# A change to a kernel

A Trainium2 kernel in Tile. Each change is traced through the code before it is run; then its result is given, and at the end why.

## The inputs

From the reference program:

~~~python
D_MODEL = 2048
BATCH = 1
SEQ = 256
DEPTH = 2
N_A = DEPTH // 2
N_B = DEPTH - N_A
N_HEADS = 16
HEAD_DIM = D_MODEL // N_HEADS
CONV_WIDTH = 3
D_FF = 4 * D_MODEL
BLOCK_Q = 128
NORM_EPS = 1e-6
kernel_name = "yoco_shortconv_stickbreaking_sandwich"
_drawn_inputs = setup_inputs
def setup_inputs(seed: int = 0) -> dict:
    key = jax.random.key(seed)
    ks = jax.random.split(key, 16)
    D = D_MODEL
    f32 = jnp.float32
    def nrm(k, shape, fan_in):
        return jax.random.normal(k, shape, f32) * (fan_in ** -0.5)
    def gain(k, shape):
        return 1.0 + 0.02 * jax.random.normal(k, shape, f32)
    return {
        "x": jax.random.normal(ks[0], (BATCH, SEQ, D), f32),
        "a_w_in": nrm(ks[1], (N_A, D, 3 * D), D),
        "a_conv_w": nrm(ks[2], (N_A, CONV_WIDTH, D), CONV_WIDTH),
        "a_w_out": nrm(ks[3], (N_A, D, D), D),
        "kv_norm_g": gain(ks[4], (D,)),
        "w_kv": nrm(ks[5], (D, 2 * D), D),
        "b_w_q": nrm(ks[6], (N_B, D, D), D),
        "b_w_o": nrm(ks[7], (N_B, D, D), D),
        "mix_pre_g": gain(ks[8], (DEPTH, D)),
        "mix_post_g": gain(ks[9], (DEPTH, D)),
        "mlp_pre_g": gain(ks[10], (DEPTH, D)),
        "mlp_post_g": gain(ks[11], (DEPTH, D)),
        "mlp_w_up": nrm(ks[12], (DEPTH, D, D_FF), D),
        "mlp_w_down": nrm(ks[13], (DEPTH, D_FF, D), D_FF),
    }
def setup_inputs(seed=0):
    import zlib
    import numpy as np
    out = dict(_drawn_inputs(seed))
    spreads = {}
    factors = {'kv_norm_g': 17.354, 'mix_post_g': 2.961, 'mlp_pre_g': 3.238, 'mlp_post_g': 3.686}
    for name, (base, spread) in spreads.items():
        noise = np.random.default_rng([zlib.crc32(name.encode()), seed]).standard_normal(out[name].shape)
        drawn = base * np.exp(spread * noise) if base else spread * noise
        out[name] = __import__('jax').numpy.asarray(drawn.astype(out[name].dtype))
    for name, factor in factors.items():
        out[name] = (out[name] * factor).astype(out[name].dtype)
    return out
~~~

## The kernel

This version passes the check below. Parts that the changes do not touch are left out, as marked.

~~~python
import numpy as np
import concourse.bass as bass
import concourse.tile as tile
from concourse import mybir
from concourse._compat import with_exitstack
F32 = mybir.dt.float32
F32R = mybir.dt.float32r
AF = mybir.ActivationFunctionType
ALU = mybir.AluOpType
P = 128
D = 2048
T = 256
NB = T // P
KD = D // P
FF = 4 * D
NH = 16
EPS = 1e-6
LEAD = 6
CH = 8
CW = CH * P
HALF = CW // 2
EDGE = 4
FIRST = 2
QUARTERS = FF // D
PAIRS = KD // 2
SLOTS = {"raw": 6, "rt": 2, "r2": 2, "hi": 6, "lo": 5, "x8": 8, "x4": 8, "c2": 12}
DMA_US = 0.0034
PROD = 0.681
LATER = 14.0
TABLES = {AF.Sqrt: "sqrt_and_others", AF.Exp: "exp_and_others", AF.Ln: "natural_log"}
IN_N = [j * KD + i for i in range(KD) for j in range(3)]
IN_ORDER = [(k, n) for k in range(KD) for n in IN_N[:LEAD]] + [(k, n) for n in IN_N[LEAD:] for k in range(KD)]
G_MIX0, G_KV, G_MIX1, G_C0, G_C1, G_C2, G_MLP0, G_MLP1 = range(8)
NG = 8
B_POST0, B_MPOST0, B_POST1, B_MPOST1 = range(4)
class Buf:
    def __init__(self, cls, shape, dt, name, bank=None):
        self.cls, self.shape, self.dt, self.name, self.bank = cls, shape, dt, name, bank
        self.slot = self.tile = self.home = self.closed = None
        self.writes, self.reads, self.users, self.owner = [], [], [], None
    def col(self, a=0, b=None):
        b = self.shape[1] if b is None else b
        return View(self, [(a, b)], lambda t: t[:, a:b])
    def view(self, spans, ap):
        return View(self, spans, ap)
class View:
    def __init__(self, buf, spans, ap):
        self.buf, self.spans, self.ap = buf, spans, ap
    def w(self):
        return self.ap(self.buf.tile)
    def r(self):
        t = self.ap(self.buf.tile)
        return t.bitcast(F32) if self.buf.dt == F32R else t
    def as3(self, pattern, **sizes):
        return View(self.buf, self.spans, lambda t: self.ap(t).rearrange(pattern, **sizes))
    def bc(self, n):
        return View(self.buf, self.spans, lambda t: self.ap(t).unsqueeze(1).to_broadcast([P, n, self.spans[0][1] - self.spans[0][0]]))
    def on(self, f):
        return View(self.buf, self.spans, lambda t: f(self.ap(t)))
class Task:
    __slots__ = (
        "eng", "dur", "fn", "preds", "succs", "left", "est", "deadline", "allocs", "frees", "start", "end",
        "seq", "kb", "table", "side", "due", "ideal", "begun", "heirs",
    )
class Plan:
    SEM = 0.18
    OVERLAP = {"DVE": 0.08, "ACT": 0.09}
    def __init__(self, slots):
        self.slots = slots
        self.tasks = []
        self.clock = 0.0
        self.banks = [None] * 8
        self.fifo = {c: [] for c in slots}
    def task(self, eng, dur, fn, reads=(), writes=(), side=False, soon=None, kb=0.0, table=None, own=(), after=()):
        t = Task()
        t.eng, t.dur, t.fn, t.seq = eng, dur, fn, len(self.tasks)
        t.begun, t.heirs = set(), []
        t.preds, t.succs, t.allocs, t.kb, t.table, t.side = set(after), [], [], kb, table, side
        t.due = self.clock + soon if soon is not None else None
        t.ideal = self.clock
        t.start = t.end = None
        for v in reads:
            b = v.buf
            for a, z, w in b.writes:
                if any(a < q and p < z for p, q in v.spans):
                    t.preds.add(w)
            if not b.home:
                b.reads += [(p, q, t) for p, q in v.spans]
            b.users.append(t)
        for b in own:
            self._own(b, t)
        for v in writes:
            b = v.buf
            if b.home and b.name == "dump":
                continue
            if b.owner is None:
                self._own(b, t)
            else:
                for p, q in v.spans:
                    for a, z, w in b.writes + b.reads:
                        if a < q and p < z:
                            t.preds.add(w)
            for p, q in v.spans:
                b.writes = [e for e in b.writes if not (p <= e[0] and e[1] <= q)]
                b.reads = [e for e in b.reads if not (p <= e[0] and e[1] <= q)]
                b.writes.append((p, q, t))
            b.users.append(t)
        for v in (*reads, *writes):
            assert not v.buf.closed, v.buf.name
            if v.buf.owner.__class__ is Task:
                t.begun.add(v.buf.owner)
        t.preds.discard(t)
        t.begun -= t.preds
        t.begun.discard(t)
        for p in t.preds:
            p.succs.append(t)
        for p in t.begun:
            p.heirs.append(t)
        self.tasks.append(t)
        if eng == "PE":
            self.clock += dur
        return t
    def _own(self, b, t):
        b.owner = t
        t.allocs.append(b)
        if b.bank is not None:
            old = self.banks[b.bank]
            if old is not None:
                t.preds.update(old.users)
                old.closed = True
            self.banks[b.bank] = b
        elif b.cls is not None:
            self.fifo[b.cls].append(b)
    def place(self):
        tasks, sem = self.tasks, self.SEM
        for t in reversed(tasks):
            d = t.ideal if t.eng == "PE" and not t.side else (t.due if t.due is not None else t.ideal + 25.0)
            for s in t.succs:
                d = min(d, s.deadline - t.dur - sem)
            t.deadline = d
            t.left = len(t.preds) + len(t.begun)
            t.est = 0.0
        free = {c: [(0.0, i) for i in range(n)] for c, n in self.slots.items()}
        live = {}
# ... lines 145 to 147 left out
        turn = {c: 0 for c in self.slots}
        ready = {e: [] for e in ("PE", "DVE", "ACT", "SP", "POOL")}
        main = [t for t in tasks if t.eng == "PE" and not t.side]
        nxt = 0
        avail = {e: 0.0 for e in ready}
# ... lines 153 to 175 left out
        def free_to_go(x):
            lst = ready[x.eng]
            i = len(lst)
            if x.eng == "SP":
                i = 0
                while i < len(lst) and lst[i].deadline <= x.deadline:
                    i += 1
            lst.insert(i, x)
        while done < len(tasks):
# ... lines 185 to 233 left out
            for b in t.allocs:
                if b.bank is None and b.cls is not None:
                    free[b.cls].sort()
                    _, b.slot = free[b.cls].pop(0)
# ... lines 238 to 240 left out
            for x in t.succs:
                x.left -= 1
                lat = sem if x.eng != e or t.kb else 0.0
                if x.eng == "PE" and x.side:
                    lat += 0.35
                x.est = max(x.est, t.end + lat)
# ... lines 247 to 253 left out
            for b in t.frees:
                live[b] -= 1
                last_use[b] = max(last_use.get(b, 0.0), t.end)
                if not live[b] and b.bank is None and b.cls is not None:
                    free[b.cls].append((last_use[b] + sem, b.slot))
                    free[b.cls].sort()
        self.order = sorted(order, key=lambda t: (t.start, t.seq))
        self.span = max(t.end for t in tasks)
    def settle(self):
        for t in self.tasks:
            t.frees = []
        seen = set()
        for t in self.tasks:
            for b in t.allocs:
                if b in seen:
                    continue
                seen.add(b)
                for u in set(b.users):
                    u.frees.append(b)
def seven(stage, i, q, j):
    if stage == "up":
        return UP_SEVEN if (q, j) != (0, 0) else ()
    if stage == "dn":
        return DN_SEVEN if (q, j) != (QUARTERS - 1, 1) else ()
    return ()
UP_SEVEN = (0, 1, 2)
DN_SEVEN = (0, 1, 2, 4)
SUMS_BY_DMA = ()
@with_exitstack
def trunk(ctx, tc, x, xT, vecs, rows, ws, hs, out):
    nc = tc.nc
    ctx.enter_context(tc.manual_schedule(engines=None))
    const = ctx.enter_context(tc.tile_pool(name="const", bufs=1))
    pages = ctx.enter_context(tc.tile_pool(name="pages", bufs=1))
    psum = ctx.enter_context(tc.tile_pool(name="ps", bufs=1, space=bass.MemoryType.PSUM))
    plan = Plan(SLOTS)
    def home(shape, dt, name):
        b = Buf(None, shape, dt, name)
        b.home = True
        b.tile = const.tile(shape, dt, name=name)
        return b
    def page(cls, shape, dt, name):
        return Buf(cls, shape, dt, name)
    def bank(i, name):
        return Buf("ps", [P, 512], F32, name, bank=i)
    gv = home([P, NG, KD], F32, "gv")
    eps = home([P, 1], F32, "eps")
    mean = home([P, P], F32, "mean")
    ones = home([P, P], F32, "ones")
    later = home([P, P], F32, "later")
    causal = home([P, P], F32, "causal")
    ident = home([P, P], F32, "ident")
    later_r = home([P, P], F32R, "later_r")
    ones_r = home([P, P], F32R, "ones_r")
    dump = home([P, 512], F32, "dump")
    stats = home([P, 256], F32, "stats")
    stats.home = False
    stats.owner = True
    used = [0]
    def g(i, k):
        return gv.view([(i * KD + k, i * KD + k + 1)], lambda t: t[:, i, k : k + 1])
    def small(n=1):
        a = used[0]
        used[0] += n
        return stats.col(a, a + n)
    def sub(v, a, b):
        lo = v.spans[0][0]
        return v.buf.col(lo + a, lo + b)
    def width(v):
        return sum(z - a for a, z in v.spans)
    def val(s):
        return s.r() if isinstance(s, View) else s
    def vs(*xs):
        return [x for x in xs if isinstance(x, View)]
    def dve(n, two=True):
        return 0.147 + (0.00105 if two else 0.00055) * n
    def act(out_, in_, func, scale=1.0, bias=0.0, accum=None, **kw):
        n = width(out_)
        dur = 0.155 + 0.000885 * n + (0.13 if isinstance(scale, View) else 0.0) + (0.19 if accum is not None else 0.0)
        def fn():
            more = {"accum_out": accum.w()} if accum is not None else {}
            if bias.__class__ is not float or bias:
                more["bias"] = val(bias)
            nc.scalar.activation(out_.w(), in_.r(), func, scale=val(scale), **more)
        return plan.task(
            "ACT", dur, fn, vs(in_, scale, bias), vs(out_, accum), table=TABLES.get(func), **kw
        )
    def tt(out_, a, b, op, **kw):
        return plan.task(
            "DVE", dve(width(out_)), lambda: nc.vector.tensor_tensor(out_.w(), a.r(), b.r(), op=op),
            [a, b], [out_], **kw
        )
    def stt(out_, a, s, b, op0, op1, **kw):
        return plan.task(
            "DVE", dve(width(out_)) + 0.06,
            lambda: nc.vector.scalar_tensor_tensor(out_.w(), a.r(), val(s), b.r(), op0=op0, op1=op1),
            vs(a, s, b), [out_], **kw
        )
    def ts(out_, a, s0, s1, op0, op1=None, **kw):
        def fn():
            more = {"op1": op1} if op1 is not None else {}
            nc.vector.tensor_scalar(out_.w(), a.r(), val(s0), val(s1), op0=op0, **more)
        return plan.task("DVE", dve(width(out_), False), fn, vs(a, s0, s1), [out_], **kw)
    def copy(out_, a, **kw):
        return plan.task("DVE", dve(width(out_), False), lambda: nc.vector.tensor_copy(out_.w(), a.r()), [a], [out_], **kw)
    def recip(v, **kw):
        return plan.task("DVE", 0.2, lambda: nc.vector.reciprocal(v.w(), v.r()), [v], [v], **kw)
    def load(out_, src, **kw):
        return plan.task("SP", 0.06, lambda: nc.sync.dma_start(out_.w(), src), [], [out_], kb=width(out_) * 0.5, **kw)
    def load_add(out_, src, **kw):
        return plan.task(
            "POOL", 1.2, lambda: nc.gpsimd.dma_start(out_.w(), src, accum_op=ALU.add), [out_], [out_],
            kb=width(out_), **kw
        )
    def store(dst, v, **kw):
        return plan.task("SP", 0.06, lambda: nc.sync.dma_start(dst, v.r()), [v], [], kb=width(v) * 0.5, **kw)
    def mm(out_, lhsT, rhs, dur, start=True, stop=True, side=False, skip=False, **kw):
        return plan.task(
            "PE", dur,
            lambda: nc.tensor.matmul(out_.w(), lhsT.w(), rhs.w(), start=start, stop=stop, skip_group_check=skip),
            [lhsT, rhs] + ([] if start else [out_]), [out_], side=side, **kw
        )
    def transposes(tos, srcs):
        def fn():
            for j, (to, src) in enumerate(zip(tos, srcs)):
                nc.tensor.matmul(
                    to.w(), src.r(), ident.tile[:], is_transpose=True, start=j == 0, stop=True, skip_group_check=True
                )
        return plan.task("PE", 0.109 * len(tos), fn, srcs + [ident.col()], tos, side=True)
    def transposed(to, src):
        transposes([to.col(j * P, (j + 1) * P) for j in range(4)], [sub(src, j * P, (j + 1) * P) for j in range(4)])
    def once(eng, dur, fn, writes, reads=()):
        return plan.task(eng, dur, fn, reads, writes)
    plan.task("ACT", 0.1, lambda: nc.scalar.dma_start(gv.tile[:], vecs.rearrange("p (g k) -> p g k", g=NG)), [], [gv.view([(0, NG * KD)], None)])
    plan.task("ACT", 0.05, lambda: None, table=TABLES[AF.Sqrt])
    once("DVE", 0.1, lambda: nc.vector.memset(eps.tile[:], EPS), [eps.col()])
    once("DVE", 0.2, lambda: nc.vector.memset(mean.tile[:], 1.0 / D), [mean.col()])
    once("DVE", 0.2, lambda: nc.vector.memset(ones.tile[:], 1.0), [ones.col()])
    def selected(b, pattern, op, multiplier):
        once("POOL", 0.5, lambda: nc.gpsimd.affine_select(
            out=b.tile[:], in_=ones.tile[:], pattern=[[pattern, P]], compare_op=op,
            fill=0.0, base=0, channel_multiplier=multiplier,
        ), [b.col()], [ones.col()])
    selected(later, -1, ALU.is_gt, 1)
    selected(causal, 1, ALU.is_gt, -1)
    selected(ident, 1, ALU.is_equal, -1)
    def masks():
        once("DVE", 0.2, lambda: nc.vector.tensor_copy(later_r.tile[:], later.tile[:]), [later_r.col()], [later.col()])
        once("DVE", 0.2, lambda: nc.vector.tensor_copy(ones_r.tile[:], ones.tile[:]), [ones_r.col()], [ones.col()])
    def lower(lo, raw, hi, gain=None):
        if gain is None:
            tt(lo, raw, hi, ALU.subtract)
        else:
            stt(lo, raw, gain, hi, ALU.mult, ALU.subtract)
    def raw_page(name):
        return page("raw", [P, CW], F32, name)
    def split(raw, name, a=0, b=CW, parts=1, gains=None):
        hi, lo = page("hi", [P, CW], F32R, "h" + name), page("lo", [P, CW], F32R, "l" + name)
        n = (b - a) // parts
        for j in range(parts):
            c = (a + j * n, a + (j + 1) * n)
            gain = gains[j] if gains else None
            act(hi.col(*c), raw.col(*c), AF.Copy, scale=1.0 if gain is None else gain)
            lower(lo.col(*c), raw.col(*c), hi.col(*c), gain)
        return hi, lo
    def chunk(w, c, name, parts=1, gains=None):
        raw = raw_page("r" + name)
        n = CW // 2 if parts == 4 else CW
        for a in range(0, CW, n):
            load(raw.col(a, a + n), w[c, :, a : a + n])
        return split(raw, name, parts=parts, gains=gains)
    def operand(name):
        return page("x8", [P, 4, 2, NB, P], F32R, name)
    def at4(k, i, b=0):
        return ((k * 2 + i) * NB + b) * P
    def blk(X, k, i, b):
        o = at4(k % 4, i, b)
        return X[k // 4].view([(o, o + P)], lambda t: t[:, k % 4, i, b, :])
    def both(X, k, i):
        o = at4(k % 4, i)
        return X[k // 4].view([(o, o + NB * P)], lambda t: t[:, k % 4, i, :, :])
    def piece(X, c, i, b):
        return X[c].view([(at4(k, i, b), at4(k, i, b) + P) for k in range(4)], lambda t: t[:, :, i, b, :])
    FORM = {"s2": 0, "s4": 1, "s3": 2, "s1": 3}
    def form(XS, j, i, f):
        o = (i * 4 + FORM[f]) * P
        return XS[j].view([(o, o + P)], lambda t: t[:, i, FORM[f], :])
    def make_forms(XS, pairs, r0, r1, name):
        lo, n = pairs[0] % 2, len(pairs)
        def part(r, k):
            return r.view(
                [((lo + p) * 2 * P + k * P, (lo + p) * 2 * P + (k + 1) * P) for p in range(n)],
                lambda t: t.rearrange("p (q k t) -> p q k t", k=2, t=P)[:, lo : lo + n, k, :],
            )
# ... lines 448 to 452 left out
        for j in pairs:
            XS[j] = page("x4", [P, 2, 4, P], F32R, f"{name}{j}")
            for r, f in ((r0, 0), (r1, 2)):
                src = r.col(j % 2 * 2 * P, (j % 2 + 1) * 2 * P).as3("p (k t) -> p k t", k=2)
# ... lines 457 to 462 left out
    def product(ps, xh, xl, hi, lo, first, last, skip):
        def fn():
            for j, (a, w) in enumerate(((xh, hi), (xh, lo), (xl, hi))):
                nc.tensor.matmul(
                    ps.w(), a.w(), w.w(), start=first and j == 0, stop=last and j == 2, skip_group_check=skip
                )
        plan.task("PE", PROD, fn, [xh, xl, hi, lo] + ([] if first else [ps]), [ps])
    class Group:
        def __init__(self, name, w, base, n, X, banks, evict, ks=1, gains=None, XS=None, sevens=(), seeds=None, qbanks=None, start=None):
            self.name, self.w, self.base, self.n, self.X, self.banks, self.evict = name, w, base, n, X, banks, evict
            self.ks, self.gains, self.XS, self.sevens, self.seeds, self.qbanks = ks, gains, XS, sevens, seeds, qbanks
            self.start = start
            self.ps, self.begun, self.split = {}, set(), {}
        def acc(self, b, c):
            if (b, c) not in self.ps:
                self.ps[b, c] = bank(self.banks[b][c], f"acc{b}{c}")
                if self.seeds is not None:
                    act(self.ps[b, c].col(), self.seeds[b][c], AF.Copy)
                    self.begun.add((b, c))
            return self.ps[b, c]
        def first(self, key):
            if key in self.begun:
                return False
            self.begun.add(key)
            return True
        def parts(self, i):
            if i not in self.split:
                gains = self.gains(i) if self.gains else None
                self.split[i] = chunk(self.w, self.base + i, f"{self.name}{i}", parts=len(gains) if gains else 1, gains=gains)
            return self.split[i]
        def half(self, b, c, i, last):
            hi, lo = self.parts(i)
            ps = self.acc(b, c)
            for k in range(self.ks):
                a = (k if self.ks == 2 else c) * HALF
                kk = i * self.ks + k
                product(
                    ps.col(), blk(self.X, kk, 0, b), blk(self.X, kk, 1, b), hi.col(a, a + HALF), lo.col(a, a + HALF),
                    self.first((b, c)), last and k == self.ks - 1, self.seeds is not None or bool(self.sevens),
                )
        def unit(self, b, i, last=False):
            for c in range(len(self.banks[b])):
                self.half(b, c, i, last)
# ... lines 506 to 533 left out
            def part(z):
                r, h = at[z]
                if r not in done:
                    done[r] = split(r, f"{name}{len(done)}", 0, r.shape[1])
                hi, lo = done[r]
                return hi.col(h * HALF, (h + 1) * HALF), lo.col(h * HALF, (h + 1) * HALF)
            X, k = self.X, 2 * j
            def a(b, q):
                return blk(X, k + q, 0, b), blk(X, k + q, 1, b)
            def s(f):
                return form(self.XS, j, 0, f), form(self.XS, j, 1, f)
            def q(i):
                if i not in self.qs:
                    self.qs[i] = bank(self.qbanks[i], f"q{i}")
                return self.qs[i].col()
            def prod(ps, key, xs, z):
                hi, lo = part(z)
                product(ps, *xs, hi, lo, self.first(key), last, True)
# ... lines 552 to 566 left out
        def mixed(self):
# ... lines 568 to 575 left out
            for j in order:
# ... lines 577 to 580 left out
                else:
                    for k in (2 * j, 2 * j + 1):
                        for b in range(NB):
                            self.unit(b, k, j == ends and k % 2 == 1)
            self.finals()
        def combine(self):
            q = self.qs
            c2 = [page("c2", [P, 512], F32, f"q{z}") for z in range(4)]
            q1, v, v5, w5 = self.sums = [z.col() for z in c2]
            act(q1, q[1].col(), AF.Copy, soon=1.0)
            tt(v, q[6].col(), q1, ALU.subtract, soon=2.0)
            tt(v5, v, q[5].col(), ALU.add, soon=3.0)
            tt(v, v, q[7].col(), ALU.add, soon=4.0)
            tt(w5, v, q[5].col(), ALU.add, soon=5.0)
        def finals(self):
            q1, w, v5, w5 = self.sums
            for (b, c), s, op in (((0, 0), q1, ALU.add), ((1, 0), w, ALU.subtract), ((0, 1), v5, ALU.add), ((1, 1), w5, ALU.add)):
                self.evict(b, c, self.ps.pop((b, c)).col(), s, op)
        def finish(self, b, c):
            self.evict(b, c, self.ps.pop((b, c)).col())
        def whole(self):
            if self.start:
                self.start()
            if self.sevens:
                self.mixed()
                return
            for i in range(self.n):
                for b in range(NB):
                    self.unit(b, i, i == self.n - 1)
            for b, c in self.order_out():
                self.finish(b, c)
        def order_out(self):
            return [(b, c) for c in range(len(self.banks[0])) for b in range(NB)]
# ... lines 614 to 629 left out
        return order
    def run(groups, enter=False, leave=False):
        units = [(gr, i) for gr in groups for i in range(gr.n)] if (enter or leave) else []
        if not units:
            for gr in groups:
                gr.whole()
            return
        first, last = EDGE if enter else 0, len(units) - (EDGE if leave else 0)
        for b in range(NB):
            for gr, i in units[:first]:
                gr.unit(b, i)
        for gr, i in units[first:last]:
            if i == 0 and gr.start is not None:
                gr.start()
            for b in range(NB):
                gr.unit(b, i, i == gr.n - 1)
            if i == gr.n - 1:
                for b, c in gr.order_out():
                    gr.finish(b, c)
        if leave:
            gr = groups[-1]
            for c in range(2):
                for i in range(gr.n - EDGE, gr.n):
                    gr.half(0, c, i, i == gr.n - 1)
                gr.finish(0, c)
            for i in range(gr.n - EDGE, gr.n):
                gr.unit(1, i, i == gr.n - 1)
            for c in range(2):
                gr.finish(1, c)
    def rows512(ap, b, c):
        return ap[b * P : (b + 1) * P, c * 512 : (c + 1) * 512]
    class Norms:
        def __init__(self, name, post, src, dst, gain=None, tbanks=(0, 1), sevens=(), last=False, then=None):
            self.name, self.src, self.dst, self.gain, self.tbanks, self.sevens, self.last = name, src, dst, gain, tbanks, sevens, last
            self.post_row, self.turn, self.then = post, 0, then
            self.ss = [small(4) for _ in range(NB)]
            self.bias = [small() for _ in range(NB)]
            self.r = [small() for _ in range(NB)]
            self.sq = [small(4) for _ in range(NB)]
            self.hs = [small() for _ in range(NB)]
            self.mg = [[None] * 4 for _ in range(NB)]
            self.X, self.XS, self.raw, self.tr = [None] * 4, {}, {}, {}
            self.h = None
        def prepare(self):
            self.gpost = [page("x4", [P, CW], F32, "gpost") for _ in range(2)]
            for z, t in enumerate(self.gpost):
                load(t.col(), rows[self.post_row][:, z * CW : (z + 1) * CW])
            self.h = [[page("x4", [P, CW], F32, f"hh{b}{z}") for z in range(2)] for b in range(NB)]
            for b in range(NB):
                for z, t in enumerate(self.h[b]):
                    load(t.col(), self.src[b * P : (b + 1) * P, z * CW : (z + 1) * CW])
        def cols(self, t, c):
            return t[c // 2].col(c % 2 * 512, (c % 2 + 1) * 512)
        def post(self, b, c, ps, scale=None):
            mg = self.mg[b][c] = page("c2", [P, 512], F32, "mg")
            act(dump.col(), ps, AF.Square, scale=1.0 if scale is None else scale, accum=sub(self.ss[b], c, c + 1), soon=1.0)
            gp = self.cols(self.gpost, c)
            if scale is None:
                tt(mg.col(), ps, gp, ALU.mult, soon=1.0)
            else:
                stt(mg.col(), ps, scale, gp, ALU.mult, ALU.mult, soon=1.0)
            if c == 2:
                t, s = self.bias[b], self.ss[b]
                tt(t, sub(s, 0, 1), sub(s, 1, 2), ALU.add)
                tt(t, t, sub(s, 2, 3), ALU.add)
                ts(t, t, 1.0 / D, EPS, ALU.mult, ALU.add)
            if c == 3:
                self.finish(b)
        def finish(self, b):
            r = self.r[b]
            act(r, sub(self.ss[b], 3, 4), AF.Sqrt, bias=self.bias[b], scale=1.0 / D)
            recip(r)
            for c in range(4):
                h = self.cols(self.h[b], c)
                stt(h, self.mg[b][c].col(), r, h, ALU.mult, ALU.add, soon=2.0 + c)
                if self.last:
                    store(rows512(self.dst, b, c), h, soon=3.0 + c)
                else:
                    self.enter(b, c, h)
            if not self.last:
                for z, t in enumerate(self.h[b]):
                    store(self.dst[b * P : (b + 1) * P, z * CW : (z + 1) * CW], t.col(), soon=25.0)
                self.squares(b)
                if b == NB - 1:
                    for c in sorted({j // 2 for j in self.sevens}):
                        make_forms(self.XS, [j for j in self.sevens if j // 2 == c], self.raw[0, c], self.raw[1, c], "us")
        def enter(self, b, c, h):
            if self.X[c] is None:
                self.X[c] = operand(f"u{c}")
            if any(j // 2 == c for j in self.sevens):
                self.raw[b, c] = page("c2", [P, 512], F32, "uraw")
            def new():
                self.turn += 1
                return bank(self.tbanks[(self.turn - 1) % (len(self.tbanks) if b else 2)], "tr")
            def turned(k, src, bs):
                wide = len(bs) == NB
                hi, lw = [both(self.X, k, i) if wide else blk(self.X, k, i, bs[0]) for i in range(2)]
                src = src.as3("p (b t) -> p b t", b=NB) if wide else src
                gain = g(self.gain, k)
                act(hi, src, AF.Copy, scale=gain)
                stt(lw, src, gain, hi, ALU.mult, ALU.subtract)
            def raw(k, src, b):
                if (b, c) in self.raw and k // 2 in self.sevens:
                    act(self.raw[b, c].col(k % 4 * P, (k % 4 + 1) * P), src, AF.Copy, scale=g(self.gain, k), soon=20.0)
            ks = range(4 * c, 4 * c + 4)
            if c == 0 or self.gain is None:
                ps = new()
                transposes([ps.col(j * P, (j + 1) * P) for j in range(4)], [sub(h, j * P, (j + 1) * P) for j in range(4)])
                if self.gain is None:
                    src = ps.col().as3("p (k t) -> p k t", k=4)
# ... lines 740 to 752 left out
            for z in range(2):
                transposes(
                    [pss[z].col((m * NB + e) * P, (m * NB + e + 1) * P) for m in range(2) for e in range(NB)],
                    [sub((self.wait[c], h)[e], (2 * z + m) * P, (2 * z + m + 1) * P) for m in range(2) for e in range(NB)],
                )
                for m in range(2):
# ... lines 759 to 763 left out
        def squares(self, b):
            s = self.sq[b]
            for c in range(4):
                act(dump.col(), self.cols(self.h[b], c), AF.Square, accum=sub(s, c, c + 1), soon=25.0)
            tt(sub(s, 0, 2), sub(s, 0, 2), sub(s, 2, 4), ALU.add)
            tt(sub(s, 0, 1), sub(s, 0, 1), sub(s, 1, 2), ALU.add)
            r = self.hs[b]
            if self.gain is None:
                act(r, sub(s, 0, 1), AF.Sqrt, bias=eps.col(), scale=1.0 / D)
                recip(r)
            else:
                ts(r, sub(s, 0, 1), 1.0 / D, EPS, ALU.mult, ALU.add)
                recip(r)
    def convolution():
        rot = {"i": -1}
        def next_bank(name):
            rot["i"] += 1
            return bank(rot["i"] % 8, name)
        stores = [page("x4", [P, CW], F32, f"tmp{z}") for z in range(5)]
        def ring(places):
            at = {"i": -1}
            def take():
                at["i"] += 1
                return places[at["i"] % len(places)]
            return take
        quarter = [stores[z].col(q * T, (q + 1) * T) for z in range(4) for q in range(4)]
        vplaces = [stores[4].col(z * (T + 2), (z + 1) * (T + 2)) for z in range(2)]
        sums, halves, convs, vring = ring(quarter[:8]), ring(quarter[8:11]), ring(quarter[11:13]), ring(vplaces)
        rstd, rstd2 = quarter[13], quarter[14]
        u = [operand(f"u{c}") for c in range(4)]
        acc = page("c2", [P, 2 * T], F32, "sumsq")
        xpair, wsplit = {}, {}
        w = ws["in"]
        def load_x(q):
            if q < KD // 2:
                xpair[q] = page("c2", [P, 2 * T], F32, "x")
                load(xpair[q].col(), xT[:, q * 2 * T : (q + 1) * 2 * T])
        at_tile = {kn: i for i, kn in enumerate(IN_ORDER)}
        def mms(tiles):
            for part in range(2):
                for ps, k, n in tiles:
# ... lines 805 to 812 left out
                    if part == 0:
                        mm(ps.col(), wv, xs, 0.231, start=k == 0, stop=False)
                    else:
                        mm(ps.col(0, T), wv, xh, 0.12, start=False, stop=k == KD - 1)
        def combined(ps):
            b = halves()
            act(b, ps.view([(0, 2 * T)], lambda t: t[:, T : 2 * T]), AF.Copy, soon=2.0)
            s = sums()
            tt(s, ps.col(0, T), b, ALU.add, soon=3.0)
            return s
        def enter(k):
            xp, gain = xpair[k // 2].col(k % 2 * T, (k % 2 + 1) * T).as3("p (b t) -> p b t", b=NB), g(G_MIX0, k)
            act(both(u, k, 0), xp, AF.Copy, scale=gain)
            stt(both(u, k, 1), xp, gain, both(u, k, 0), ALU.mult, ALU.subtract)
            if k % 2:
                if k == 1:
                    act(acc.col(), xpair[0].col(), AF.Square, soon=20.0)
                else:
                    sq = page("c2", [P, 2 * T], F32, "sq")
                    act(sq.col(), xpair[k // 2].col(), AF.Square, soon=20.0)
                    tt(acc.col(), acc.col(), sq.col(), ALU.add, soon=25.0)
        y = [None] * 4
        state = {"scale": False}
        def statistics():
            tt(acc.col(0, T), acc.col(0, T), acc.col(T, 2 * T), ALU.add)
            ps = bank(LEAD - 1, "ms")
            mm(ps.col(0, T), mean.col(), acc.col(0, T), 0.44)
            act(rstd, ps.col(0, T), AF.Sqrt, bias=eps.col())
            recip(rstd)
            tt(rstd2, rstd, rstd, ALU.mult)
            state["scale"] = True
        for o in (0, T + 2):
            v = stores[4].col(o, o + 2)
            plan.task("DVE", 0.1, lambda v=v: nc.vector.memset(v.w(), 0.0), [], [v])
        def conv_tile(i, sx, sc, sb):
            tt(sx, sx, sc, ALU.mult)
            v = vring()
            tt(sub(v, 2, T + 2), sx, rstd2, ALU.mult)
            c = convs()
            act(c, sub(v, 2, T + 2), AF.Copy, scale=g(G_C2, i))
            stt(c, sub(v, 1, T + 1), g(G_C1, i), c, ALU.mult, ALU.add)
            stt(c, sub(v, 0, T), g(G_C0, i), c, ALU.mult, ALU.add)
            tt(sb, sb, rstd, ALU.mult)
            tt(sb, sb, c, ALU.mult)
            if y[i // 4] is None:
                y[i // 4] = operand("y4")
            src = sb.as3("p (b t) -> p b t", b=NB)
            act(both(y, i, 0), src, AF.Copy)
            tt(both(y, i, 1), src, both(y, i, 0), ALU.subtract)
# ... lines 862 to 875 left out
        for i in range(LEAD // 3, KD):
            new = []
            for j in range(3):
                ps = next_bank("acc")
                for k in range(0, KD, CH):
                    mms([(ps, k + m, IN_N[3 * i + j]) for m in range(CH)])
                if not state["scale"]:
                    statistics()
                new.append(combined(ps))
# ... lines 885 to 890 left out
    SETS = ([[0, 1], [2, 3]], [[4, 5], [6, 7]])
    def qset(s):
        (a, b), (c, d) = SETS[s]
        return {5: a, 7: b, 1: c, 6: d}
    side = {"set": 1}
    def next_set():
        s = side["set"]
        side["set"] = 1 - s
        return SETS[s], qset(1 - s)
    def mlp(i, before, after):
        part = [[[None] * 2 for _ in range(NB)] for _ in range(2)]
        for q in range(QUARTERS):
            hid, hidS, raws = [None] * 4, {}, {}
            dn_sevens = sorted({p for j in range(2) for p in seven("dn", i, q, j)})
            def up_evict(j, banks):
                def evict(b, c, ps, add=None, op=None):
                    n = 2 * j + c
                    if add is None:
                        st = page("c2", [P, 512], F32, "relu")
                        act(st.col(), ps, AF.Relu, soon=1.5)
                        st = st.col()
# ... lines 912 to 933 left out
            for j in range(2):
                banks, qb = next_set()
                gr = Group(
                    f"u{i}{q}{j}", ws[f"up{i}{q}"], j * KD, KD, before.X, banks, up_evict(j, banks),
                    XS=before.XS, sevens=seven("up", i, q, j), qbanks=qb,
                )
                run([gr], enter=(q, j) == (0, 0))
            def down_evict(j):
                def evict(b, c, ps, add=None, op=None):
# ... lines 943 to 945 left out
                    if part[j][b][c] is None:
                        part[j][b][c] = page("c2", [P, 512], F32, "part")
                    to = part[j][b][c].col()
                    if add is None:
# ... lines 950 to 955 left out
            for j in range(2):
                banks, qb = next_set()
                seeds = None if q == 0 else [[part[j][b][c].col() for c in range(2)] for b in range(NB)]
                gr = Group(
                    f"d{i}{q}{j}", ws[f"dn{i}{q}"], j * KD, KD, hid, banks, down_evict(j),
                    XS=hidS, sevens=seven("dn", i, q, j), seeds=seeds, qbanks=qb,
# ... lines 962 to 965 left out
                if q == QUARTERS - 1 and j == 0:
                    after.prepare()
                run([gr], leave=leave)
    def sublayer(norms, j):
        return lambda b, c, ps: norms.post(b, 2 * j + c, ps)
    mix0 = Norms("mix0", B_POST0, x, hs, gain=G_MLP0, sevens=UP_SEVEN)
    kv = Norms("kv", B_MPOST0, hs, hs)
    mix1 = Norms("mix1", B_POST1, hs, hs, gain=G_MLP1, sevens=UP_SEVEN)
    end = Norms("end", B_MPOST1, hs, out, last=True)
    def two_groups(name, w, X, norms):
        grs = []
        for j in range(2):
            banks, _ = next_set()
            grs.append(Group(f"{name}{j}", w, j * KD, KD, X, banks, sublayer(norms, j)))
        norms.tbanks = [banks[b][c] for b in range(NB) for c in range(2)]
        return grs
    outs = two_groups("o", ws["out"], y, mix0)
    outs[0].start = mix0.prepare
    run(outs, leave=True)
    mlp(0, mix0, kv)
    W3 = T + P
    v = [[None] * 4 for _ in range(NB)]
    o = [None] * 4
    logs, gone, rq = {}, {}, []
    rot = {"z": 0, "other": 0}
    def abank(name):
        kind = "z" if name == "z" else "other"
        rot[kind] += 1
        return bank((4 if kind == "z" else 6) + rot[kind] % 2, name)
    A = {}
    chain = [None]
    def tabled(t):
        if chain[0] is not None and chain[0] not in t.preds:
            t.preds.add(chain[0])
            chain[0].succs.append(t)
        chain[0] = t
        return t
    def to_attention():
        masks()
        A["k"] = [page("x4", [P, CW], F32, "kT") for _ in range(2)]
        A["q"] = page("x4", [P, CW], F32, "qT")
        A["l"] = [page("x4", [P, CW], F32, "lb") for _ in range(3)] + [page("c2", [P, 512], F32, "lb") for _ in range(2)]
        A["g"] = page("x8", [P, D], F32R, "gone")
        A["t"], A["m"] = [page("c2", [P, 512], F32, z) for z in ("tk", "lm")]
        for b in range(NB):
            r = small()
            ts(r, kv.hs[b], float(P) ** -0.5, None, ALU.mult)
            rq.append(r)
    def kview(hd, a, b):
        return A["k"][(hd // 4) % 2].col(hd % 4 * T + a, hd % 4 * T + b)
    def qview(hd, a, b):
        return A["q"].col(hd % 4 * T + a, hd % 4 * T + b)
    def lb(hd):
        i = hd % 8
        return A["l"][i // 2].col(i % 2 * W3, (i % 2 + 1) * W3) if i < 6 else A["l"][i - 3].col(0, W3)
    def diagonal(v_):
        lo = v_.spans[0][0]
        return v_.buf.view(
            [(lo, lo + P), (lo + 2 * P, lo + 3 * P)],
            lambda t: t[:, lo : lo + W3].rearrange("p (a b) -> p a b", b=P)[:, 0:3:2, :],
        )
    cc = causal.view([(0, P)], lambda t: t[:].unsqueeze(1).to_broadcast([P, 2, P]))
    def scores(hd):
        z = bank(4 + hd % 2, "z")
        def fn():
            nc.tensor.matmul(z.tile[:, :T], kview(hd, 0, P).w(), qview(hd, 0, T).w(), start=True, stop=True)
            nc.tensor.matmul(z.tile[:, T:W3], kview(hd, P, T).w(), qview(hd, P, T).w(), start=True, stop=True)
        plan.task("PE", 0.68, fn, [kview(hd, 0, T), qview(hd, 0, T)], [z.col(0, W3)], side=True)
        e = lb(hd)
        act(e, z.col(0, W3), AF.Abs, soon=LATER + 2.0)
        tabled(act(e, e, AF.Exp, scale=-1.0, soon=LATER + 3.0))
        logs[hd] = z, e
    def log_sigmoids(hds):
        for hd in hds:
            z, e = logs[hd]
            zz = z.col(0, W3)
            tabled(act(e, e, AF.Ln, bias=1.0, soon=LATER + 4.0))
            stt(e, zz, 0.0, e, ALU.min, ALU.subtract, soon=LATER + 5.0)
            lm = A["m"].col(0, W3)
# ... lines 1045 to 1048 left out
            gone[hd] = first, second
            for part, src, n in ((first, sub(lm, 0, T), T), (second, sub(lm, T, W3), P)):
                act(sub(part, 0, n), src, AF.Copy, soon=LATER + 8.0)
                tt(sub(part, n, 2 * n), src, sub(part, 0, n), ALU.subtract, soon=LATER + 9.0)
    def weights(hd):
        e, (first, second) = logs[hd][1], gone.pop(hd)
        ex, ey = abank("ex"), abank("ey")
        def fn():
            nc.tensor.matmul(ex.tile[:], later_r.tile[:], first.w(), start=True, stop=False)
            nc.tensor.matmul(
                ex.tile[:].rearrange("p (a t) -> p a t", a=2)[:, :, P:], ones_r.tile[:],
                second.w().rearrange("p (a t) -> p a t", a=2), start=False, stop=True,
            )
            nc.tensor.matmul(ey.tile[:, :T], later_r.tile[:], second.w(), start=True, stop=True)
        plan.task("PE", 0.5, fn, [first, second, later_r.col(), ones_r.col()], [ex.col(), ey.col(0, T)], side=True)
        for a in range(2):
            tt(sub(e, 0, T), sub(e, 0, T), ex.col(a * T, (a + 1) * T), ALU.add, soon=LATER + 2.0)
            tt(sub(e, T, W3), sub(e, T, W3), ey.col(a * P, (a + 1) * P), ALU.add, soon=LATER + 3.0)
        tabled(act(e, e, AF.Exp, soon=LATER + 4.0))
        tt(diagonal(e), diagonal(e), cc, ALU.mult, soon=LATER + 5.0)
    def mixed(hd, at=None):
        a = logs.pop(hd)[1]
        ot = abank("o") if at is None else bank(at, "o")
        vv = [v[b][hd // 4].col(hd % 4 * P, (hd % 4 + 1) * P) for b in range(NB)]
        def fn():
            nc.tensor.matmul(ot.tile[:, :T], vv[0].w(), sub(a, 0, T).w(), start=True, stop=False)
            nc.tensor.matmul(ot.tile[:, P:T], vv[1].w(), sub(a, T, W3).w(), start=False, stop=True)
# ... lines 1076 to 1079 left out
        act(both(o, hd, 0), src, AF.Copy, soon=LATER + 2.0)
        tt(both(o, hd, 1), src, both(o, hd, 0), ALU.subtract, soon=LATER + 3.0)
    def keep_v(b, c, ps):
        v[b][c] = page("c2", [P, 512], F32, "v")
        if b == 0 or c < 2:
            act(v[b][c].col(), ps, AF.Copy, scale=kv.hs[b], soon=2.0)
        else:
            ts(v[b][c].col(), ps, kv.hs[b], None, ALU.mult, soon=2.0)
    def heads_of(j, kind, scale, then=None):
        def evict(b, c, ps):
            t = A["t"].col()
            act(t, ps, AF.Copy, scale=scale(b), soon=1.0)
            tr = abank("tr")
            transposed(tr, t)
            to = (A["k"][j % 2] if kind == "k" else A["q"]).view(
                [(m * T + b * P, m * T + (b + 1) * P) for m in range(4)],
                lambda s: s[:, :].rearrange("p (k t) -> p k t", k=4)[:, :, b * P : (b + 1) * P],
            )
            copy(to, tr.col().as3("p (k t) -> p k t", k=4), soon=2.5)
            if b == 1 and then:
                then()
        return evict
    def slots(j):
        def pair(p):
            return (2 * p, 2 * p + 1)
# ... lines 1105 to 1120 left out
    def k_gains(i, tiles):
        return lambda c: [g(i, (c * tiles + m) % KD) for m in range(tiles)]
    def values(j):
        banks = [[0, 1], [2, 3]] if j else [[4, 5], [6, 7]]
        return Group(f"v{j}", ws[f"v{j}"], 0, KD, kv.X, banks, lambda b, c, ps: keep_v(b, 2 * j + c, ps), gains=k_gains(G_KV, 1))
    groups = [values(0)]
    for j in range(4):
        for i, (kind, scale) in enumerate((("k", lambda b: kv.hs[b]), ("q", lambda b: rq[b]))):
# ... lines 1129 to 1137 left out
    def keep_v1(b, c, ps):
        keep_v(b, 2 + c, ps)
        if (b, c) == (1, 1):
            for n, hd in enumerate(A["rest"]):
                mixed(hd, 4 + n % 4)
# ... lines 1143 to 1151 left out
    def tile_of(b):
        if b.tile is None:
            if b.bank is not None:
                b.tile = psum.tile(b.shape, b.dt, tag=f"b{b.bank}", name=b.name)
            else:
                b.tile = pages.tile(b.shape, b.dt, tag=f"{b.cls}{b.slot}", name=b.name)
# ... lines 1158 to 1164 left out
def columns(v):
    return v.reshape(KD, P).T
def tiled(w, order):
    k, n = w.shape
    t = w.reshape(k // P, P, n // P, P).transpose(0, 2, 1, 3)
    ks, ns = zip(*order)
    t = t[list(ks), list(ns)]
    return np.ascontiguousarray(
        t.reshape(len(order) // CH, CH, P, P).transpose(0, 2, 1, 3).reshape(len(order) // CH, P, CW)
    )
def banded(w, cols=CW, sevens=None):
    k, n = w.shape
    m = CW // cols
    t = w.reshape(k // (P * m), m, P, n // cols, cols).transpose(3, 0, 2, 1, 4)
    t = np.ascontiguousarray(t.reshape(-1, P, CW))
    for gi, pairs in enumerate(sevens or ()):
        for j in pairs:
            a = gi * (k // P) + 2 * j
            c0, c1 = t[a].copy(), t[a + 1].copy()
            t[a] = np.concatenate([c0[:, :HALF], c1[:, HALF:]], axis=1)
            t[a + 1] = np.concatenate([c1[:, :HALF], c0[:, HALF:]], axis=1)
    return t
def kernel(**inputs):
# ... lines 1188 to 1219 left out
    ap = {
        k: nc.dram_tensor(k, v.shape, _mybir.dt.from_np(v.dtype), kind="ExternalInput").ap()
        for k, v in arrays.items()
    }
    hs = nc.dram_tensor("hs", (T, D), _mybir.dt.float32, kind="Internal").ap()
    out = nc.dram_tensor("out", (T, D), _mybir.dt.float32, kind="ExternalOutput").ap()
# ... lines 1226 to 1232 left out
~~~

## The check

Each version is built for the chip and then run in the instruction-level simulator with its race detector on. The run must end, and the outputs must be finite and agree with the reference within bounds. A version can fail by a data race, a semaphore race, a deadlock, NaN or inf, wrong values, a read of memory that it has not written, or a refusal by the build. The simulator fills memory that was never written with NaN and refuses most reads of bytes that still belong to an earlier tile. Tile gives a tile its slot at its first write; tiles of one tag take their slots in the order in which the code first writes them, while other ready work may be reordered; a deadlock over slots is found when the kernel is built.

## Change 1, to the kernel above

~~~diff
--- before.py
+++ after.py
@@ -306,16 +306,12 @@
     later_r = home([P, P], F32R, "later_r")
     ones_r = home([P, P], F32R, "ones_r")
     dump = home([P, 512], F32, "dump")
-    stats = home([P, 256], F32, "stats")
-    stats.home = False
-    stats.owner = True
-    used = [0]
     def g(i, k):
         return gv.view([(i * KD + k, i * KD + k + 1)], lambda t: t[:, i, k : k + 1])
     def small(n=1):
-        a = used[0]
-        used[0] += n
-        return stats.col(a, a + n)
+        b = home([P, n], F32, "stat")
+        b.home, b.owner = False, True
+        return b.col()
     def sub(v, a, b):
         lo = v.spans[0][0]
         return v.buf.col(lo + a, lo + b)
@@ -648,21 +644,18 @@
                     gr.finish(b, c)
         if leave:
             gr = groups[-1]
-            for c in range(2):
-                for i in range(gr.n - EDGE, gr.n):
-                    gr.half(0, c, i, i == gr.n - 1)
-                gr.finish(0, c)
-            for i in range(gr.n - EDGE, gr.n):
-                gr.unit(1, i, i == gr.n - 1)
-            for c in range(2):
-                gr.finish(1, c)
+            for b in range(NB):
+                for c in range(2):
+                    for i in range(gr.n - EDGE, gr.n):
+                        gr.half(b, c, i, i == gr.n - 1)
+                    gr.finish(b, c)
     def rows512(ap, b, c):
         return ap[b * P : (b + 1) * P, c * 512 : (c + 1) * 512]
     class Norms:
         def __init__(self, name, post, src, dst, gain=None, tbanks=(0, 1), sevens=(), last=False, then=None):
             self.name, self.src, self.dst, self.gain, self.tbanks, self.sevens, self.last = name, src, dst, gain, tbanks, sevens, last
             self.post_row, self.turn, self.then = post, 0, then
-            self.ss = [small(4) for _ in range(NB)]
+            self.ss = [[small() for _ in range(4)] for _ in range(NB)]
             self.bias = [small() for _ in range(NB)]
             self.r = [small() for _ in range(NB)]
             self.sq = [small(4) for _ in range(NB)]
@@ -682,7 +675,7 @@
             return t[c // 2].col(c % 2 * 512, (c % 2 + 1) * 512)
         def post(self, b, c, ps, scale=None):
             mg = self.mg[b][c] = page("c2", [P, 512], F32, "mg")
-            act(dump.col(), ps, AF.Square, scale=1.0 if scale is None else scale, accum=sub(self.ss[b], c, c + 1), soon=1.0)
+            act(dump.col(), ps, AF.Square, scale=1.0 if scale is None else scale, accum=self.ss[b][c], soon=1.0)
             gp = self.cols(self.gpost, c)
             if scale is None:
                 tt(mg.col(), ps, gp, ALU.mult, soon=1.0)
@@ -690,14 +683,14 @@
                 stt(mg.col(), ps, scale, gp, ALU.mult, ALU.mult, soon=1.0)
             if c == 2:
                 t, s = self.bias[b], self.ss[b]
-                tt(t, sub(s, 0, 1), sub(s, 1, 2), ALU.add)
-                tt(t, t, sub(s, 2, 3), ALU.add)
+                tt(t, s[0], s[1], ALU.add)
+                tt(t, t, s[2], ALU.add)
                 ts(t, t, 1.0 / D, EPS, ALU.mult, ALU.add)
             if c == 3:
                 self.finish(b)
         def finish(self, b):
             r = self.r[b]
-            act(r, sub(self.ss[b], 3, 4), AF.Sqrt, bias=self.bias[b], scale=1.0 / D)
+            act(r, self.ss[b][3], AF.Sqrt, bias=self.bias[b], scale=1.0 / D)
             recip(r)
             for c in range(4):
                 h = self.cols(self.h[b], c)
~~~

### Trace

1. Hunks in order.
(a) `stats` (one [P, 256] F32 home tile) and `used` go. `small(n)` now does `b = home([P, n], F32, "stat")`, sets `b.home, b.owner = False, True`, returns `b.col()`. Touches pool `const` (`bufs=1`), one new tile per call, every one named "stat".
(b) `run`, `leave` branch: both blocks b now go column by column: the four edge chunks of (b, c), then `finish(b, c)`. Touches the accumulator banks of the last group and its hi/lo pages.
(c) `Norms.__init__`: `self.ss` becomes 2 lists of 4 separate one-column buffers.
(d) `post`: `accum=self.ss[b][c]`; the partial sums read `s[0]`, `s[1]`, `s[2]`.
(e) `finish`: the Sqrt reads `self.ss[b][3]`.

2. Hunk (b), order of the edge. Before, b = 1 ran `gr.unit(1, i, ...)`, both columns per chunk, then two finishes. Now for (1, 0): i = 12, 13, 14, 15 through `half(1, 0, i, i == 15)`, then `finish(1, 0)`; then the same for (1, 1). With EDGE = 4 and n = 16 the main loop covers i = 0 to 11, so every (b, c) still gets 16 chunks. `first((b, c))` was set by chunk 0, so no start is repeated. `last` lands on i = 15 with `ks == 1`. The accumulators are distinct entries of `banks[b][c]`, so one group's closing leaves the other banks alone. The arithmetic is the same.

3. Do the hi/lo pages suffice? `parts(i)` caches in `self.split`, so chunks 12 to 15 stay live until (1, 1) is done. Four hi and four lo against SLOTS 6 and 5. The old order also held four through block 0 and on into block 1. Two hi and one lo remain for later work. No shortage arises from these lines.

4. Do the evictions still come in an order that `post` accepts? For j = 1 the calls are (0,2), (0,3), (1,2), (1,3). `c == 2` forms `bias` before `c == 3` calls `finish(b)`. For each b that is the needed order.

5. Hunks (c) to (e), values. Old: four columns of one slice. New: four buffers, each a view of span (0, 1). `tt(t, s[0], s[1], ALU.add)` and the next line read written columns; the Sqrt adds column 3 through `scale=1.0 / D` and `bias`. Sums agree. `self.sq` is still one `small(4)`, and `sub(s, 0, 2)` starts at lo = 0 of its own buffer, so it stays in range. The ops remain fp32 SBUF operands on ACT and DVE, legal for both.

6. Does Plan's own bookkeeping accept the new buffers? `owner = True` skips `_own`, as it did for `stats`; `cls` is None, so no slot of `self.slots` is taken; `home` False records reads. Per-buffer hazards are recorded as they were per column. `v.buf.owner.__class__ is Task` is False, so no `begun` edge is made. The planner therefore sees nothing wrong, and it also knows nothing of slots in pool `const`.

7. What slots do the tiles get in `const`? The allocation is `b.tile = const.tile(shape, dt, name=name)`: no `tag`. Tiles of one tag share `bufs` slots, here one. The default tag comes from the tile's name. Could the tag be something taken from the assignment `b.tile` instead? Then gv, eps, mean, ones, ident and the rest, all allocated by that one line, would share a single slot while living together, and the starting kernel could not build. They are told apart by the distinct `name` that each call passes. The repeated names in `pages` ("mg", "part") are no counterexample, since `tile_of` gives `tag=f"{b.cls}{b.slot}"` there. So every `small()` tile, named "stat", falls under one tag with one slot.

8. How many, and do their lives overlap? Each Norms calls `small` 8 times for ss, 2 for bias, 2 for r, 2 for sq, 2 for hs: 16. Four Norms make 64, plus 2 in `to_attention` for `rq`. Those that are written compete for one slot, which is handed over at the first write and released after the last access.

9. First trips. `run(outs, leave=True)`: group o0 ends with `order_out()`: (0,0), (1,0), (0,1), (1,1).
- `post(0, 0)`: ACT Square writes ss[0][0], which takes the slot.
- `post(1, 0)`: ACT Square writes ss[1][0], its first write; it needs the slot that ss[0][0] holds.
- ss[0][0] is released only after `tt(t, s[0], s[1], ALU.add)`, which is traced at `post(0, 2)` in group o1.
- That `tt` also reads s[1] = ss[0][1], whose first write, at `post(0, 1)`, needs the same slot.
So the reader that would free ss[0][0] needs data in a tile that cannot begin until ss[0][0] is freed.

10. Could another order escape? `Plan.place` may move tasks, and lines of it are unseen, so the first "stat" written might be another. But `tt(t, s[0], s[1], ...)` has three different "stat" tiles as operands (t is `bias[b]`): the inputs must both hold data at once. With one slot no order of writes satisfies that. A middle case is equal: the Sqrt reads ss[b][3] and `bias[b]` and writes `r[b]`. The last, `ts(r, kv.hs[b], ...)`, reads one "stat" and first writes another. The cycle is on every schedule.

11. Might it be a read of another tile's bytes rather than a stall? Tile makes the later tile's first write wait for the release of the earlier one, and the wait is met during construction, before simulation starts. Stale reads are not reached.

12. Space, should the tiles get separate slots: 66 small tiles replace 1 KiB. The shapes of the "rt" and "r2" pages lie in unseen lines, so the total cannot be formed. This stays a lesser possibility of refusal.

13. Weighing. The reordering of the edge and the split of ss hold as arithmetic and as planned hazards. The fault is the constant name in `home([P, n], F32, "stat")`: one tag, `bufs=1`, tiles that must live together. The forecast is a slot deadlock that the build finds. The remaining doubt is whether equal names in a pool are made separate, or refused by a name check, by the builder.

Verdict before the run: it deadlocks (chance of passing: 7 in 100).

### Result

The version deadlocked.

~~~text
DeadlockException: Deadlock detected!
Tile stat_77 (needed by I-3000, InstActivation from kernel.py::333) is waiting for a slot of tag 'stat' (without tag= or offset=, a tile's tag is its name) of pool 'const' (bufs=1); all of that tag's slots are held by stat_76.
Tile ro110_3034 (needed by I-3035, InstDMACopy from kernel.py::358) is waiting for a slot of tag 'raw1' of pool 'pages' (bufs=1); all of that tag's slots are held by ro14_2905.
If the tiles on a line above must be live at the same time, raise bufs= for their tag or give some of them another tag.
  line 1219, in kernel: with _tile.TileContext(nc) as tc:
~~~

## Trying a fix

Step 7 names the slip and steps 8 to 10 the cycle: stat_77 waits for tag 'stat' of pool 'const' (bufs=1), held by stat_76. The 'raw1' line, ro110_3034 behind ro14_2905 in 'pages', likely follows from that stall. A repair must give each planner buffer its own live columns.

~~~diff
--- before.py
+++ after.py
@@ -309,7 +309,12 @@
     def g(i, k):
         return gv.view([(i * KD + k, i * KD + k + 1)], lambda t: t[:, i, k : k + 1])
+    stats = const.tile([P, 128], F32, name="stats")
+    used = [0]
     def small(n=1):
-        b = home([P, n], F32, "stat")
-        b.home, b.owner = False, True
+        a = used[0]
+        used[0] += n
+        b = Buf(None, [P, n], F32, f"stat{a}")
+        b.owner = True
+        b.tile = stats[:, a : a + n]
         return b.col()
     def sub(v, a, b):
~~~

One tile under its own tag leaves no slot to wait for, while every `small` call keeps a separate planner buffer on disjoint columns. Four Norms use 22 columns each and `rq` two: 90 of 128. The tile takes 512 bytes per partition, below the old 1 KiB, where 66 padded tiles could take more. The new risks are slicing a view already sliced from the tile, and a fault in the reordered edge that the deadlock hid; both look small. Chance of passing: 88 in 100.

The patched version passed the check.

The pass confirms that disjoint columns of one tile remove the wait over the slot, and that slicing the early view builds. The patch cures the fault for the check but gives up part of the change: the statistics share one allocated tile again, though each keeps its own planner buffer. The reordered edge passed only together with the rest, and the patched version was not run on a chip. The space remark compared no full total.

## Why change 1 failed

The rule that decides the case is in the message: without a tag or offset, "a tile's tag is its name", and `const` is opened with `bufs=1`. `home` passes no tag, so only distinct names keep its tiles apart. Before the change the statistics were columns of one `stats` tile, which needs no second slot. The planner cannot warn: these buffers have `cls` None and `owner` True.

On a chip. The build stops while the instructions are being ordered, so no program exists and nothing reaches a chip.

The trace in hindsight. Steps 7 to 10 decided it: no tag, so the name is the tag; one slot; an add with three of the tiles as operands. Step 7 inferred the tag rule from the other `home` tiles, and the message now states it. Step 9's order of first writes is the order in which the code creates the tasks, which `place` may change. Which two statistics met is not named, and step 10 made the cycle independent of that. The result settles the closing doubt: equal names were neither made separate nor refused. Step 12's space doubt stays open, since the patched version holds one tile of [P, 128] and never allocates 66.

To carry over. When one shared tile is split into many made by a helper, check that the tiles that must be live together get names or tags of their own, or slots enough: SBUF or PSUM tiles of equal name in one pool, made without `tag=` or `offset=`, share the `bufs` slots of one tag. With `bufs=1`, an instruction needing two such SBUF or PSUM tiles can never be ordered.
